# A change to a kernel

A Trainium2 kernel in Tile. Each change is traced through the code before it is run; then its result is given, and at the end why.

## The inputs

From the reference program:

~~~python
D_MODEL = 1024
BATCH = 1
SEQ = 256
DEPTH = 2
GRID_W = 64
HEAD_DIM = 64
A_Q_HEADS = 8
A_KV_HEADS = 2
ROPE_THETA = 10000.0
Q_BLOCK = 128
B_HEADS = 4
WIN_R = 8
WIN_C = 16
C_HEADS = 4
CONV_K = 5
GDN_CHUNK = 64
N_EXPERTS = 32
N_GROUPS = 8
TOP_K = 2
D_EXPERT = 512
DN_ALPHA = (2 * DEPTH) ** 0.25
DN_BETA = (8 * DEPTH) ** -0.25
A_Q_W = A_Q_HEADS * HEAD_DIM
A_KV_W = A_KV_HEADS * HEAD_DIM
B_W = B_HEADS * HEAD_DIM
C_W = C_HEADS * HEAD_DIM
IN_SPLITS = (A_Q_W, A_KV_W, A_KV_W,
             B_W, B_W, B_W,
             C_W, C_W, C_W, C_W,
             C_HEADS, C_HEADS, C_HEADS, C_HEADS,
             3 * D_MODEL)
IN_VALUE_BLOCKS = (2, 5, 8)
D_IN = sum(IN_SPLITS)
kernel_name = "hybrid_gqa_natten_gdn_moe_deepnorm"
F32 = jnp.float32
_drawn_inputs = setup_inputs
def setup_inputs(seed: int = 0) -> dict:
    key = jax.random.key(seed)
    ks = jax.random.split(key, 32)
    D = D_MODEL
    def nrm(k, shape, scale):
        return jax.random.normal(k, shape, F32) * scale
    col_scale = jnp.concatenate([
        jnp.full((n,), DN_BETA if i in IN_VALUE_BLOCKS else 1.0, F32)
        for i, n in enumerate(IN_SPLITS)]) * (D ** -0.5)
    dt = jnp.exp(jax.random.uniform(ks[8], (DEPTH, 2, C_HEADS), F32, math.log(1e-3), math.log(1e-1)))
    return {
        "x": nrm(ks[0], (BATCH, SEQ, D), 1.0),
        "ln0_g": 1.0 + nrm(ks[1], (D,), 0.01),
        "ln0_b": nrm(ks[2], (D,), 0.01),
        "w_in": jax.random.normal(ks[3], (DEPTH, D, D_IN), F32) * col_scale,
        "q_norm_g": 1.0 + nrm(ks[4], (DEPTH, HEAD_DIM), 0.01),
        "k_norm_g": 1.0 + nrm(ks[5], (DEPTH, HEAD_DIM), 0.01),
        "na_rpb": nrm(ks[6], (DEPTH, B_HEADS, 2 * WIN_R - 1, 2 * WIN_C - 1), 0.02),
        "conv_w": nrm(ks[7], (DEPTH, CONV_K, 3 * C_W), CONV_K ** -0.5),
        "A_log": jnp.log(jax.random.uniform(ks[9], (DEPTH, 2, C_HEADS), F32, 1.0, 16.0)),
        "dt_bias": dt + jnp.log(-jnp.expm1(-dt)),
        "gdn_norm_g": 1.0 + nrm(ks[10], (DEPTH, HEAD_DIM), 0.01),
        "w_branch_a": nrm(ks[11], (DEPTH, A_Q_W, D), A_Q_W ** -0.5),
        "w_branch_b": nrm(ks[12], (DEPTH, B_W, D), B_W ** -0.5),
        "w_branch_c": nrm(ks[13], (DEPTH, C_W, D), C_W ** -0.5),
        "w_out": nrm(ks[14], (DEPTH, D, D), DN_BETA * D ** -0.5),
        "ln1_g": 1.0 + nrm(ks[15], (DEPTH, D), 0.01),
        "ln1_b": nrm(ks[16], (DEPTH, D), 0.01),
        "w_router": nrm(ks[17], (D, N_EXPERTS), D ** -0.5),
        "router_bias": nrm(ks[18], (N_EXPERTS,), 0.01),
        "w1": nrm(ks[19], (DEPTH, N_EXPERTS, D, D_EXPERT), D ** -0.5),
        "w3": nrm(ks[20], (DEPTH, N_EXPERTS, D, D_EXPERT), DN_BETA * D ** -0.5),
        "w2": nrm(ks[21], (DEPTH, N_EXPERTS, D_EXPERT, D), DN_BETA * D_EXPERT ** -0.5),
        "ln2_g": 1.0 + nrm(ks[22], (DEPTH, D), 0.01),
        "ln2_b": nrm(ks[23], (DEPTH, D), 0.01),
    }
def setup_inputs(seed=0):
    import zlib
    import numpy as np
    out = dict(_drawn_inputs(seed))
    spreads = {}
    factors = {'ln0_g': 3.529,
     'ln0_b': 3.622,
     'q_norm_g': 8.0,
     'k_norm_g': 8.0,
     'na_rpb': 21.942,
     'gdn_norm_g': 8.0,
     'w_branch_a': 3.1,
     'ln1_g': 3.003,
     'ln1_b': 2.896,
     'ln2_g': 3.489,
     'ln2_b': 3.156}
    for name, (base, spread) in spreads.items():
        noise = np.random.default_rng([zlib.crc32(name.encode()), seed]).standard_normal(out[name].shape)
        drawn = base * np.exp(spread * noise) if base else spread * noise
        out[name] = __import__('jax').numpy.asarray(drawn.astype(out[name].dtype))
    for name, factor in factors.items():
        out[name] = (out[name] * factor).astype(out[name].dtype)
    return out
~~~

## The kernel

This version passes the check below. Parts that the changes do not touch are left out, as marked.

~~~python
import math
from contextlib import ExitStack, contextmanager
import numpy as np
import concourse.bass as bass
import concourse.tile as tile
from concourse import mybir
from concourse._compat import with_exitstack
F32 = mybir.dt.float32
F32R = mybir.dt.float32r
BF16 = mybir.dt.bfloat16
I32 = mybir.dt.int32
AF = mybir.ActivationFunctionType
OP = mybir.AluOpType
AX = mybir.AxisListType
PSUM = bass.MemoryType.PSUM
DRAM = bass.MemoryType.DRAM
D = 1024
S = 256
DEPTH = 2
NE = 32
NG = 8
F = 512
DIN = 5648
ALPHA = (2 * DEPTH) ** 0.25
NR = 15
NL = 7
NW = 4
NU = 4
AHEAD = 5
SPLIT = 3
EVERY = 12, 2
FREED = 1
PRI = 1000
SPRI = 400
XFREE = 'bqk'
RSPAWN, RLAG = "gc0", 7.52
POOL = (1, 2, 5, 13, 14, 15, 17, 18, 21, 23, 50, 62)
LAGS = {
# ... lines 39 to 44 left out
ORDER = ("ga0", "cqk", "cz", "cv", "akv", "aq", "ga1", "bqk", "bv", "gb0", "gb1", "gc0", "gc1")
CAP = 64
BIG = 1e30
TINY = 2.0 ** -126
CONST = {}
def _tie(n):
    i = np.arange(n)
    return np.where(i[None, :] < i[:, None], 0.0, TINY).reshape(1, n * n)
# ... lines 53 to 85 left out
    cols, at = [], 0
# ... lines 87 to 92 left out
_CONSTS = _consts()
KEPT = CONST["l2f"][0]
def bcast(ap, n=128):
    return bass.AP(tensor=ap.tensor, offset=ap.offset, ap=[[0, n]] + [list(x) for x in ap.ap])
@with_exitstack
def kernel_body(ctx: ExitStack, tc: tile.TileContext, a: dict, out: bass.AP):
    nc = tc.nc
    V, G, A, T, SP = nc.vector, nc.gpsimd, nc.scalar, nc.tensor, nc.sync
    cp = ctx.enter_context(tc.tile_pool(name="cp", bufs=1))
    ps = ctx.enter_context(tc.tile_pool(name="ps", bufs=1, space=PSUM))
    dr = ctx.enter_context(tc.tile_pool(name="dr", bufs=2, space=DRAM))
    scope, stacks = {}, {}
    def open_pool(side, name):
        if side in stacks:
            stacks.pop(side).close()
        stacks[side] = ExitStack()
        scope[side] = stacks[side].enter_context(
            tc.tile_pool(name=name + side[0], bufs=1, side=side, reuse_waits="tile"))
    @ctx.callback
    def close_pools():
        for side in ("right", "left"):
            stacks.pop(side).close()
    def pinned():
        return tc.manual_schedule(engines={mybir.EngineType.PE})
    def st(shape, tag, name, bufs=1, dt=F32, side="left"):
        return scope[side].tile(list(shape), dt, tag=tag, name=name, bufs=bufs)
    PLACES = {"X": {}, "B": {"big8": 1024, "cy1": 512, "cs0": 512}, "A": {"qTA": 1024, "gcs": 512, "cy0": 512},
# ... lines 120 to 128 left out
    BANKS = {"acc": 3, "one": 1, "s": 4}
    def bank(tag, name, shape=(128, 512)):
        return ps.tile(list(shape), F32, tag=tag, name=name, bufs=BANKS[tag])
    def tt(eng, o, x, y, op):
        return eng.tensor_tensor(out=o, in0=x, in1=y, op=op).ins
    def ts(eng, o, x, s1, op0, s2=None, op1=None):
        if op1 is None:
            eng.tensor_scalar(out=o, in0=x, scalar1=s1, scalar2=None, op0=op0)
        else:
            eng.tensor_scalar(out=o, in0=x, scalar1=s1, scalar2=s2, op0=op0, op1=op1)
    def stt(o, x, s, y, op0, op1):
        return V.scalar_tensor_tensor(out=o, in0=x, scalar=s, in1=y, op0=op0, op1=op1)
    clock = [0.0]
    def mm(o, l, r, start, stop):
        ins = T.matmul(o, l, r, start=start, stop=stop, skip_group_check=True).ins
        n = int(np.prod(r.shape[1:])) * (4 if r.dtype == F32 else 1)
        clock[0] += (0.66 if l.shape[-1] < 128 and n < 1024 else 1.0) * (n / 2400 + 0.015)
        return ins
    def tp(o, i):
        T.transpose(o, i, ident)
        clock[0] += 0.22
    def split(hi, lo, src, eng=V):
        return A.copy(hi, src).ins, eng.tensor_tensor(out=lo, in0=src, in1=hi.bitcast(F32), op=OP.subtract).ins
    def mm3(o, l, r, start, stop):
        (lh, ll), (rh, rl) = l, r
        mm(o, lh, rh, start, False)
        mm(o, lh, rl, False, False)
        mm(o, ll, rh, False, stop)
    cst = cp.tile([128, KEPT], F32, name="cst")
    def C(n):
        at, k = CONST[n]
        return cst[:, at:at + k] if at < KEPT else scope["cst"][:, at - KEPT:at - KEPT + k]
    def new_unit(x, name):
        return st((128, 1024), x, f"{x}_{name}", NW if x == "w" else NU, dt=F32 if x == "w" else F32R)
# ... lines 163 to 177 left out
    mhalf = cp.tile([128, 16], F32, name="mhalf")
    before, ones = (cp.tile([128, 128], BF16, name=n) for n in ("before", "ones"))
    rbias = cp.tile([128, NE], F32, name="rbias")
    h = cp.tile([128, 2, D], F32, name="h")
    hv = h.rearrange("p t (q k) -> p t k q", k=8)
    def rsqrt(o, x, scale, eps, n):
        with tc.high_priority(offset=PRI):
            ts(V, o, x, scale, OP.mult, eps, OP.add)
            return G.tensor_tensor(out=o, in0=o, in1=mhalf[:, :n], op=OP.pow)
    def bn(t, j, src=None):
        return V.bn_stats(out=scope["stats"][t][:, 6 * j:6 * j + 6],
                          in_=src[j] if src else h[:, t, j * 512:(j + 1) * 512]).ins
    def statistics(t, src=None, eps=1e-5, first=0):
        bs, mv = scope["stats"][t][:, :12], scope["stats"][t][:, 12:16]
        for j in range(first, 2):
            bn(t, j, src)
        V.bn_aggr(out=mv[:, 0:2], in_=bs)
        scope["rsqrt"] = rsqrt(mv[:, 2:3], mv[:, 1:2], 1.0, eps, 1)
        return mv
    def layernorm(t, gg, gb, src=None, eps=1e-5):
        normalise(t, gg, gb, statistics(t, src, eps), src)
    def centred(t, n, gg, mv, src=None):
        hs = h[:, t, n * 512:(n + 1) * 512]
        stt(hs, src[n] if src else hs, mv[:, 0:1], gg[:, n * 512:(n + 1) * 512], OP.subtract, OP.mult)
    def shifted(t, n, gb, mv):
        hs = h[:, t, n * 512:(n + 1) * 512]
        scope["normalised"] = stt(hs, hs, mv[:, 2:3], gb[:, n * 512:(n + 1) * 512], OP.mult, OP.add).ins
    def normalise(t, gg, gb, mv, src=None):
        for n in range(2):
            centred(t, n, gg, mv, src)
        for n in range(2):
            shifted(t, n, gb, mv)
    def stream(srcs, first, beside):
        loaded, ready = [], []
        def load():
            src, name = srcs[len(loaded)]
            k, n = src.shape[1:]
            w = (first.pop("w", None) or new_unit("w", name))[:, :k * n].rearrange("p (k f) -> p k f", k=k)
            SP.dma_start(w, src)
            loaded.append(w)
            beside(len(loaded))
        def cut():
            i = len(ready)
            w, name = loaded[i], srcs[i][1]
            k, n = w.shape[1:]
            u = [(first.pop(x, None) or new_unit(x, name))[:, :k * n].rearrange("p (k f) -> p k f", k=k)
                 for x in ("uh", "ul")]
            with tc.high_priority(offset=SPRI) if i >= SPLIT else ExitStack():
                made = split(u[0], u[1], w, G if i in POOL else V)
            ready.append(u)
            return made
        at = [0]
        def take():
            i = at[0]
            at[0] += 1
            for _ in range(2):
                while len(loaded) < min(len(srcs), i + AHEAD, len(ready) + NW):
                    load()
                while len(ready) < min(len(loaded), i + SPLIT):
                    cut()
            return ready[i]
# ... lines 239 to 241 left out
    def mixer(l, fetch, norm):
        gap, mix, gc, ym, units = scope["mixer"]
        sides, done = [], set()
        def spawn(name, gen, lag=0.0):
            sides.append([clock[0] + lag, name, gen, 0])
        def step(x):
            try:
                lag = next(x[2])
            except StopIteration:
                sides.remove(x)
                done.add(x[1])
                return
            if lag is None:
                lag = LAGS[x[1]][x[3]]
                x[3] += 1
            x[0] = clock[0] + lag
        def pump():
            for x in list(sides):
                if x[0] <= clock[0]:
                    step(x)
        def wait(name):
            while name not in done:
                x = min(sides, key=lambda x: x[0])
                clock[0] = max(clock[0], x[0])
                step(x)
        wi = a["w_in"][l]
        srcs = []
        def want(name, c0, w):
            for u in range(4):
                srcs.append((wi[256 * u:256 * u + 256, c0:c0 + w].rearrange("(k p) f -> p k f", p=128),
                             f"{name}{l}{u}"))
        COLS = {"cqk": (1536, 512), "cz": (2304, 272), "cv": (2048, 256), "akv": (512, 256), "aq": (0, 512),
# ... lines 274 to 279 left out
        NK = {"a": 4, "b": 2, "c": 2}
# ... lines 281 to 291 left out
        at = 0
# ... lines 293 to 306 left out
        def of(n, *shape):
            names = "abcd"[:len(shape)]
            w = where[n][:, :int(np.prod(shape))]
            if len(shape) == 1:
                return w
            return w.rearrange(f"p ({' '.join(names)}) -> p {' '.join(names)}", **dict(zip(names, shape)))
        def free(*gs):
            freed.update(gs)
            fetch_freed(FREED)
        def fetch_freed(n=NR):
            while n and places and places[0] in freed:
                places.pop(0)
                fetch()
                n -= 1
        take, cut = stream(srcs, units, lambda i: fetch_freed(int(len(srcs) - i >= EVERY[0] or i % EVERY[1] == 0)))
        def turn_in(t):
            ts_ = slice(t * 128, (t + 1) * 128)
            for j in range(2):
                b = bank("s", f"tp{l}{t}{j}")
                for k in range(4):
                    tp(b[:, k * 128:(k + 1) * 128], h[:, t, (4 * j + k) * 128:(4 * j + k + 1) * 128])
                bv = b.rearrange("p (k s) -> p k s", k=4)
                scope["turned"] = split(th[:, 4 * j:4 * j + 4, ts_], tl[:, 4 * j:4 * j + 4, ts_], bv)
# ... lines 330 to 344 left out
        def act(k, t=None):
            s = slice(0, S) if t is None else slice(t * 128, (t + 1) * 128)
            return th[:, k, s], tl[:, k, s]
        x8 = lambda ap: ap.rearrange("p (x d) -> p x d", d=64)
        first = scope["rsqrt"].ins
        cw, al, gn, wr = of("cw", 6, 5), of("al", 2, 8), of("gn", 3, 64), of("wr", 8, NE)
# ... lines 351 to 425 left out
        def chan(bs, uh, ul, u, k, m0, n):
            for m in range(n):
                c = slice((m0 + m) * 128, (m0 + m + 1) * 128)
                mm3(bs[m // 2][:, (m % 2) * S:(m % 2 + 1) * S], (uh[:, k, c], ul[:, k, c]),
                    act(2 * u + k), u == 0 and k == 0 and m % 2 == 0, u == 3 and k == 1)
# ... lines 431 to 475 left out
        def key_line(bs):
            for t in range(2):
                A.copy(vA[:, t], bs[t][:, 128:256])
                norm_rope(bs[t][:, :128], t, 2, 1, kA[:, t, :, 0], f"k{l}{t}")
                A.copy(kA[:, t, :, 1], kA[:, t, :, 0])
            yield
            b = bank("s", f"kTA{l}")
            for g_ in range(2):
                for t in range(2):
                    tp(b[:, g_ * 256 + t * 128:g_ * 256 + (t + 1) * 128], kA[:, t, g_].rearrange("p a d -> p (a d)"))
            A.copy(kT.rearrange("p g s -> p (g s)"), b)
# ... lines 487 to 499 left out
        def delta_line(vbank, zb):
# ... lines 501 to 516 left out
            def dh(ap8):
                return ap8.rearrange("p (d h) -> p d h", d=2)[:, :, None, :].to_broadcast([128, 2, 2, 4])
# ... lines 519 to 538 left out
            E = [E01[:, 0], E01[:, 1], E2m[:, 0]]
# ... lines 540 to 565 left out
            for i, (d, tri, lc) in enumerate(((0, "trif", "l2f"), (0, "strf", "l3f"), (1, "trib", "l2b"))):
                R = Rs[i]
# ... lines 568 to 630 left out
            Z = of("big7", 2, 8, 64)
# ... lines 632 to 655 left out
            d1 = dr.tile([16, 128, 16], F32, tag="d1", name=f"d1{l}")
# ... lines 657 to 671 left out
            d2 = dr.tile([2, 16, 128, 16], F32, tag="d2", name=f"d2{l}")
# ... lines 673 to 677 left out
            X = of("big5", 16, 64)
            Y = of("big6", 16, 64)
# ... lines 680 to 686 left out
            def mats(o, lt, rt):
                for x in range(8):
                    for c2 in range(2):
                        p0 = c2 * 64
                        mm(o[p0:p0 + 64, x * 64:x * 64 + 64], lt[p0:p0 + 64, x], rt[p0:p0 + 64, x], True, True)
# ... lines 692 to 734 left out
            def omm(l_, r_, t, c2, col, w):
                mm(ob[c2 * 64:c2 * 64 + 64, t * 256 + col:t * 256 + col + w], l_, r_, c2 not in started, True)
                started.add(c2)
# ... lines 738 to 815 left out
        def scores(heads, name):
            bs = [bank("s", f"s_{name}{hp}") for hp in range(2)]
            for t in range(2):
                for b, (q, k, _) in zip(bs, heads):
                    mm(b[:, t * 256:(t + 1) * 256], q[:, t * 128:(t + 1) * 128], k, True, True)
            return bs
# ... lines 822 to 836 left out
        def turn(pr, name):
            b = bank("s", f"pT_{name}")
            for kt in range(2):
                for t in range(2):
                    tp(b[:, kt * 256 + t * 128:kt * 256 + (t + 1) * 128], pr[:, t, kt * 128:(kt + 1) * 128])
            A.copy(pr.rearrange("p k s -> p (k s)"), b)
            return pr
        def values(br, m, pTs, vs):
            b = bank("s", f"o_{br}{l}{m}")
            for kt in range(2):
                for hp in range(2):
                    mm(b[hp * 64:hp * 64 + 64, :256], vs[hp][:, kt], pTs[hp][:, kt], kt == 0, kt == 1)
            split(yT[br][0][:, m], yT[br][1][:, m], b[:, :256])
# ... lines 850 to 867 left out
        def pair_a(m):
            g_ = m // 2
            return ([(qTA[p:p + 64, m], kT[p:p + 64, g_], None) for p in (0, 64)],
                    [vA[:, :, g_ * 64:g_ * 64 + 64]] * 2)
        bqk, vB = of("qA", 2, 2, S), of("kA", 2, 256)
        def pair_b(m):
            ub = of("ub", 2, 6, 64)
            with tc.issue_after(first):
                G.dma_start(ub, a["rpb"][l][:, 2 * m:2 * m + 2])
            def bias(i):
                return lambda t: ub[:, i, 2 - 2 * t:6 - 2 * t].rearrange("p a b -> p (a b)")
            return ([(bqk[p:p + 64, 0, m], bqk[p:p + 64, 1, m], bias(i)) for i, p in enumerate((0, 64))],
                    [vB[:, :, (2 * m + i) * 64:(2 * m + i) * 64 + 64] for i in range(2)])
        def attention_line():
            while not {"key", "query"} <= done:
                yield 1.0
            yield from attention("a", [lambda m=m: pair_a(m) for m in range(4)])
            while "b" not in done:
                yield 1.24
            yield from attention("b", [lambda m=m: pair_b(m) for m in range(2)])
            free("H")
        gth = {("a", n): mix[:, :, n * 512:(n + 1) * 512] for n in range(2)}
        def projections():
            for i, n in enumerate(ORDER):
# ... lines 892 to 895 left out
                if n == "cqk":
# ... lines 897 to 903 left out
                    conv(1, bs[1])
                elif n == "cz":
                    zb = [bank("acc", f"cz{l}{t}") for t in range(2)]
                    for u in range(4):
                        uh, ul = take()
                        for k in range(2):
                            for t in range(2):
                                mm3(zb[t][:, :272], act(2 * u + k, t), (uh[:, k], ul[:, k]),
                                    u == 0 and k == 0, u == 3 and k == 1)
                            yield
                elif n == "cv":
                    vbank = bank("acc", f"cv{l}")
                    for u in range(4):
# ... lines 917 to 920 left out
                    spawn("delta", delta_line(vbank, zb))
                elif n == "akv":
                    spawn("key", key_line((yield from token_major(n, 256))))
                elif n == "aq":
                    spawn("query", query_line((yield from token_major(n, 512))))
                elif n == "bqk":
                    bs = [bank("acc", f"bqk{l}{i}") for i in range(2)]
                    for u in range(4):
# ... lines 929 to 932 left out
                    for i in range(2):
                        A.copy(bqk[:, i].rearrange("p m s -> p (m s)"), bs[i])
                elif n == "bv":
                    bs = yield from token_major(n, 256)
                    for t in range(2):
# ... lines 938 to 949 left out
        def merge(br):
            nk = NK[br]
            w = 1024 // nk
            for u in range(nk):
                uh, ul = take()
                for t in range(2):
# ... lines 956 to 963 left out
                    if br != "a":
                        tt(G if br == "b" or t else V, mix[:, t, sl], mix[:, t, sl], x, OP.add)
                    if br == "c" and u == 1 and t == 0:
                        turn_mix(0)
                    yield
        def turn_mix(half):
            for k in (4 * half, 4 * half + 2):
                b = bank("s", f"tpm{l}{k}")
                for j in range(2):
                    for t in range(2):
                        tp(b[:, j * 256 + t * 128:j * 256 + (t + 1) * 128], mix[:, t, (k + j) * 128:(k + j + 1) * 128])
                bv = b.rearrange("p (k s) -> p k s", k=2)
                m = slice(k % 4, k % 4 + 2)
                A.mul(mh[half][:, m], bv, 0.5)
                stt(ml[half][:, m], bv, 0.5, mh[half][:, m].bitcast(F32), OP.mult, OP.subtract)
        def project():
            bs = [[bank("one" if t and n else "acc", f"wo{l}{t}{n}") for n in range(2)] for t in range(2)]
            def products(us, u, n, t):
                for k in range(2):
                    kk = 2 * u + k
                    tok = slice(t * 128, (t + 1) * 128)
                    mm3(bs[t][n], (mh[u // 2][:, kk % 4, tok], ml[u // 2][:, kk % 4, tok]), (us[0][:, k], us[1][:, k]), kk == 0, kk == 7)
            for u in range(2):
                for n in range(2):
                    us = take()
                    for t in range(2):
                        products(us, u, n, t)
                        yield
                    if u == 0 and n == 0:
                        turn_mix(1)
                        for i, name in enumerate(("ln1_g", "ln1_b")):
# ... lines 995 to 997 left out
            lgs = []
            fold = gap[:, :NE]
            V.tensor_reduce(out=fold, in_=ident.rearrange("p (j e) -> p e j", e=NE), axis=AX.X, op=OP.add)
            def residual(t, n):
                hs = h[:, t, n * 512:(n + 1) * 512]
                stt(hs, hs, ALPHA, bs[t][n], OP.mult, OP.add)
            def turn_out(t, j):
                b = bank("s", f"hx{l}{t}{j}")
                for k in range(4):
                    tp(b[:, k * 128:(k + 1) * 128], h[:, t, (4 * j + k) * 128:(4 * j + k + 1) * 128])
                A.copy(hx[:, t, 4 * j:4 * j + 4], b.rearrange("p (k s) -> p k s", k=4))
            def logits(t, j):
                if j == 0:
                    lgs.append(bank("s", f"lt{l}{t}"))
                for i in range(4):
                    mm(lgs[t][i * NE:(i + 1) * NE, :128], gwr[:, 4 * j + i], hx[:, t, 4 * j + i], j == 0, j == 1)
            def scaled(t, mv):
                part = gap[:, 64 + t * 128:192 + t * 128]
                copied = A.copy(part, lgs[t][:, :128]).ins
                lgs[t] = bank("s", f"lg{l}{t}")[:, :NE]
                scope["chosen"] = mm(lgs[t], part, fold, True, True)
                stt(lgs[t], lgs[t], mv[:, 2:3], bwr, OP.mult, OP.add)
                A.activation(lgs[t], lgs[t], AF.Exp, scale=-1.0)
                return copied
# ... lines 1022 to 1055 left out
            for i, op in ((0, OP.mult), (1, OP.add)):
                tt(G, hs, hs, mix[:, i, 512:], op)
            scope["logits"] = lgs
        spawn("attention", attention_line())
        for _ in projections():
# ... lines 1061 to 1065 left out
            if br == "c":
                wait("delta")
            for _ in merge(br):
                pump()
        for _ in project():
            pass
        fetch_freed()
    def fetcher(l):
        todo = []
        for e in range(NE + 1):
            if e < NE:
                for i in range(2):
                    for n in ("w1", "w3"):
                        todo.append((a[n][l][e].rearrange("(p k) f -> p k f", k=8)[:, 4 * i:4 * i + 4], f"{n}{l}{e}{i}"))
            if e:
                for i in range(2):
                    todo.append((a["w2"][l][e - 1][256 * i:256 * i + 256].rearrange("(p k) f -> p k f", k=2),
                                 f"w2{l}{e - 1}{i}"))
        got, at, lefts = [], [0], {}
        def left(j):
            return st((128, 2048), f"wl{j}", f"wl{l}{j}{len(got)}")
        def fetch(limit=NR):
            i = len(got)
            if i < min(limit, len(todo)):
                src, name = todo[i]
                right = i % (NR + NL) < NR
                j = i % (NR + NL) - NR
                w = st((128, 2048), "wr", name, NR, side="right") if right else lefts.pop(j, None) or left(j)
                w = w.rearrange("p (k f) -> p k f", k=src.shape[1])
                for k in [slice(0, None)] if i + 1 < len(todo) else [slice(0, 1), slice(1, 2)]:
                    SP.dma_start(w[:, k], src[:, k])
                got.append(w)
        def slab():
            at[0] += 1
            while len(got) < at[0]:
                fetch(at[0])
            return got[at[0] - 1]
        return fetch, slab, lambda js: lefts.update((j, left(j)) for j in js)
    def moe(l, fetch, slab, reserve):
        P, W, X, PT, ops, hid, hidT = {}, {}, {}, {}, {}, {}, {}
        new = {"P": lambda q: st((128, 2, 4, 64), "P", f"P{l}{q}", dt=F32R),
               "W": lambda p: st((128, 2, 2, 64), "W", f"W{l}{p}", 2),
               "PT": lambda p: st((128, 256), "PT", f"PT{l}{p}", dt=F32R),
               "hid": lambda e: st((128, 256), "hid", f"hid{l}{e}"),
               "hidT": lambda e: st((128, 2, 128), "hidT", f"hidT{l}{e}")}
        X[2] = st((128, 8, 2, 64), "xg", f"xg{l}2")
        W[0], W[1], P[0], PT[0] = (new[n](p) for n, p in (("W", 0), ("W", 1), ("P", 0), ("PT", 0)))
        rt = st((128, 288), "rt", f"rt{l}")
        scratch = st((128, 2048), "op", f"rs{l}")
        hid[0], hidT[0] = (new[n](0) for n in ("hid", "hidT"))
        fl = st((128, 1), "fl", f"fl{l}", dt=I32)
        reserve((1, 0, 2, 3))
        hs = [st((128, 2, 8, 128), n, f"{n}{l}", dt=F32R) for n in ("hh", "hl")]
        reserve((4, 5, 6))
        for _ in range(NL):
            fetch(NR + NL)
        def transpose_h(hx, t, name):
            for j in range(2):
                b = bank("s", f"{name}{t}{j}")
                for k in range(4):
                    for i in range(2):
                        mm(b[:, k * 128:(k + 1) * 128], hs[i][:, t, 4 * j + k].bitcast(F32), ident, i == 0, i == 1)
                A.copy(hx[:, 4 * j:4 * j + 4], b.rearrange("p (k s) -> p k s", k=4))
        pin = pinned()
        pin.__enter__()
        yb = [[bank("one" if t and n else "acc", f"my{l}{t}{n}") for n in range(2)] for t in range(2)]
        def start(t, n):
            mm(yb[t][n], ident, h[:, t, n * 512:(n + 1) * 512], True, False)
        with tc.issue_after(scope["chosen"]):
            start(0, 0)
            start(0, 1)
            start(1, 0)
            start(1, 1)
        for j in range(2):
            for t in range(2):
                k = slice(4 * j, 4 * j + 4)
                split(hs[0][:, t, k], hs[1][:, t, k], hv[:, t, k], G)
        comb, pos = (rt[:, 64 * i:64 * i + 64].rearrange("p (t e) -> p t e", t=2) for i in range(2))
        s, sel, loss = (scratch[:, 64 * i:64 * i + 64].rearrange("p (t e) -> p t e", t=2) for i in range(3))
        both = scratch[:, 192:224].bitcast(BF16).rearrange("p (t e) -> p t e", t=2)
        d4 = scratch[:, 256:512].rearrange("p (g i j) -> p g i j", i=4, j=4)
        d8 = scratch[:, 512:640].rearrange("p (t i j) -> p t i j", i=8, j=8)
        sm = rt[:, 128:].rearrange("p (a b) -> p a b", a=10)
        hi, lo = (sm[:, 2 * i:2 * i + 2].rearrange("p a b -> p (a b)").rearrange("p (x c) -> p x c", c=2)
                  for i in range(2))
        m1, ml, gs, ge = (sm[:, 4 + i] for i in range(4))
        r2 = sm[:, 8]
        slotw = r2[:, 12:14]
        for t in range(2):
            ts(V, s[:, t], scope["logits"][t], 1.0, OP.add)
        V.reciprocal(s, s)
        tt(V, sel, s, rbias[:, None, :].to_broadcast([128, 2, NE]), OP.add)
        gv = sel.rearrange("p t (g c) -> p (t g) c", c=4)
        pairs = lambda ap, n: (ap[:, :, None, :].to_broadcast([128, ap.shape[1], n, n]),
                               ap[:, :, :, None].to_broadcast([128, ap.shape[1], n, n]))
        tie = lambda d, n: C("tie").rearrange("p (i j) -> p i j", j=8)[:, None, :n, :n].to_broadcast([128, d.shape[1], n, n])
        tt(V, hi, gv[:, :, 0::2], gv[:, :, 1::2], OP.max)
        tt(V, lo, gv[:, :, 0::2], gv[:, :, 1::2], OP.add)
        tt(V, m1, hi[:, :, 0], hi[:, :, 1], OP.add)
        tt(V, ml, lo[:, :, 0], lo[:, :, 1], OP.max)
        tt(V, gs, m1, ml, OP.max)
        tt(V, d4, *pairs(gv, 4), OP.subtract)
        tt(V, d8, *pairs(gs.rearrange("p (t g) -> p t g", t=2), 8), OP.subtract)
        beaten = tt(V, d8, d8, tie(d8, 8), OP.is_ge)
        V.tensor_reduce(out=ge.rearrange("p (t g) -> p t g", t=2), in_=d8, axis=AX.X, op=OP.max)
        with tc.issue_after(beaten):
            tt(V, d4, d4, tie(d4, 4), OP.is_ge)
        V.tensor_reduce(out=loss.rearrange("p t (g c) -> p (t g) c", c=4), in_=d4, axis=AX.X, op=OP.add)
        stt(both.rearrange("p t (g c) -> p (t g) c", c=4), loss.rearrange("p t (g c) -> p (t g) c", c=4), 1.5,
            ge[:, :, None].to_broadcast([128, 16, 4]), OP.is_lt, OP.is_gt)
        b = bank("s", f"rk{l}")
        mm(b[:, 0:32], before, both[:, 0], True, True)
        mm(b[:, 32:64], ones, both[:, 0], True, False)
        mm(b[:, 32:64], before, both[:, 1], False, True)
        mm(b[:, 64:96], ones, both[:, 0], True, False)
        ranked = mm(b[:, 64:96], ones, both[:, 1], False, True)
        rkv = b[:, 0:64].rearrange("p (t e) -> p t e", t=2)
        stt(pos, rkv, 1.0, both, OP.add, OP.mult)
        pin.__exit__(None, None, None)
        def general():
            flag = nc.values_load(fl[0:1, 0:1], min_val=0, max_val=S)
            with tc.If(flag > CAP):
                hy = st((128, 8, 128), "xg", f"hy{l}")
                w = st((128, 2, 256), "P", f"ow{l}")
                u = st((128, 256), "hid", f"ou{l}")
                over = sm[:, 9, 0:1]
                with tc.For_i(0, NE) as e:
                    def part(n, i):
                        view = "o (k p) f -> p (o k) f" if n == "w2" else "o (p k) f -> p (o k) f"
                        src = a[n][l][bass.ds(e, 1)].rearrange(view, p=128)
                        per = src.shape[2] // 256
                        G.dma_start(w[:, i % 2], src[:, i // per, i % per * 256:i % per * 256 + 256])
                        return w[:, i % 2]
                    for t in range(2):
                        stt(over, pos[:, t, bass.ds(e, 1)], CAP + 0.5, comb[:, t, bass.ds(e, 1)], OP.is_gt, OP.mult)
                        transpose_h(hy, t, f"hy{l}")
                        b1, b3 = (bank("s", f"o{i}{l}{t}") for i in (1, 3))
                        for b, n in ((b1, "w1"), (b3, "w3")):
                            for i in range(16):
                                mm(b[:, i % 2 * 256:i % 2 * 256 + 256], hy[:, i // 2], part(n, i), i == 0, i > 13)
                        for half in range(2):
                            f = slice(half * 256, half * 256 + 256)
                            A.activation(u, b1[:, f], AF.Tanh, scale=0.5)
                            stt(u, u, 1.0, b1[:, f], OP.add, OP.mult)
                            stt(u, u, over, b3[:, f], OP.mult, OP.mult)
                            bt = bank("s", f"ot{l}{t}{half}")
                            for k in range(2):
                                tp(bt[:, k * 128:(k + 1) * 128], u[:, k * 128:(k + 1) * 128])
                            A.copy(u, bt[:, :256])
                            for i in range(8):
                                k, n = i // 4, i % 4
                                mm(yb[t][n // 2][:, n % 2 * 256:n % 2 * 256 + 256], u[:, k * 128:(k + 1) * 128],
                                   part("w2", 8 * half + i), False, False)
        def select(q):
            P[q] = P.get(q) or new["P"](q)
            for t in range(2):
                tt(V, P[q][:, t], pos[:, t, 4 * q:4 * q + 4][:, :, None].to_broadcast([128, 4, 64]),
                   C("slot")[:, None, :].to_broadcast([128, 4, 64]), OP.is_equal)
        def weigh(p):
            W[p] = W.get(p) or new["W"](p)
            for t in range(2):
                tt(G, W[p][:, t], P[p // 2][:, t, p % 2 * 2:p % 2 * 2 + 2].bitcast(F32),
                   comb[:, t, 2 * p:2 * p + 2][:, :, None].to_broadcast([128, 2, 64]), OP.mult)
        def place(p):
            if p % 3 < 2:
                return h[:, p % 3].rearrange("p (k e s) -> p k e s", k=8, e=2)
            return st((128, 8, 2, 64), "xg", f"xg{l}{p}")
        def gather(q, k0):
            for p in (2 * q, 2 * q + 1):
                X[p] = X.get(p) or place(p)
            b = bank("s", f"xg{l}{q}{k0}")
            for k in range(2):
                for i in range(2):
                    for t in range(2):
                        mm(b[:, k * 256:(k + 1) * 256], hs[i][:, t, k0 + k], P[q][:, t].rearrange("p e s -> p (e s)"),
                           k == 0 and t == 0 and i == 0, k == 1 and t == 1 and i == 1)
            bv = b.rearrange("p (k x e s) -> p k x e s", k=2, x=2, e=2)
            for x in range(2):
                (A.copy if x else V.tensor_copy)(X[2 * q + x][:, k0:k0 + 2], bv[:, :, x])
        def transpose_P(p):
            b = bank("s", f"PT{l}{p}")
            for t in range(2):
                tp(b[:, t * 128:(t + 1) * 128], W[p][:, t].rearrange("p e s -> p (e s)"))
            PT[p] = PT.get(p) or new["PT"](p)
            V.tensor_reduce(out=slotw[:, p % 2:p % 2 + 1], in_=b[:, :256], axis=AX.X, op=OP.max)
            ts(V, PT[p], b[:, :256], 0.0, OP.is_gt)
        def up(e):
            b = bank("s", f"h13{l}{e}")
            for half in range(2):
                if e == 0 and half:
                    gather(0, 4)
                    gather(0, 6)
                for i in range(2):
                    w = slab()
                    for k in range(4):
                        for hf in range(2):
                            mm(b[hf * 64:hf * 64 + 64, i * 256:(i + 1) * 256],
                               X[e // 2][:, 4 * half + k, e % 2], w[:, k, hf * 256:(hf + 1) * 256],
                               k == 0 and half == 0 and i == 0, k == 3 and half == 1)
            u = hid[e] = hid.get(e) or new["hid"](e)
            A.activation(u, b[:, :256], AF.Tanh, scale=0.5)
            stt(u, u, 1.0, b[:, :256], OP.add, OP.mult)
            scope["last"] = [tt(V, u, u, b[:, 256:], OP.mult)]
        def transpose_hid(e):
            b = bank("s", f"hT{l}{e}")
            for j in range(2):
                tp(b[:, j * 128:(j + 1) * 128], hid[e][:, j::2])
            hidT[e] = hidT.get(e) or new["hidT"](e)
            scope["last"].append(A.copy(hidT[e].rearrange("p j s -> p (j s)"), b[:, :256]).ins)
        def down(e):
            bs = [bank("s", f"mo{l}{e}{n}") for n in range(1 + (e == NE - 1))]
            bs = [bs[0], bs[-1]]
            for hf in range(2):
                w2 = slab()
                for j in range(2):
                    for n in range(2):
                        mm(bs[n][n * 64:n * 64 + 64], hidT[e][:, j, hf * 64:hf * 64 + 64],
                           w2[:, j, n * 512:(n + 1) * 512], hf == 0 and j == 0, hf == 1 and j == 1)
            p = e // 2
            if e % 2 == 0:
                ops[p] = st((128, 2, 1024), "op", f"op{l}{p}", dt=F32R)
            q = slice(e % 2 * 64, e % 2 * 64 + 64)
            w = slotw[q, p % 2:p % 2 + 1]
            for n in range(2):
                src, (hi, lo) = bs[n][n * 64:n * 64 + 64], (ops[p][q, i, n * 512:(n + 1) * 512] for i in range(2))
                A.activation(hi, src, AF.Copy, scale=w)
                stt(lo, src, w, hi.bitcast(F32), OP.mult, OP.subtract)
        def combine(p):
            for t in range(2):
                for n in range(2):
                    for i in range(2):
                        mm(yb[t][n], PT[p][:, t * 128:(t + 1) * 128], ops[p][:, i, n * 512:(n + 1) * 512],
                           False, i == 1 and p == NE // 2 - 1)
        def expert_step(e):
            q = e // 4 + 1
            more = e < NE and q < NE // 4
            if e < NE:
                if more and e % 4 == 1:
                    select(q)
                if e % 2 == 0 and e:
                    weigh(e // 2)
                up(e)
            if e:
                down(e - 1)
            if more and e % 4 > 1:
                for k0 in (0, 2):
                    gather(q, e % 4 // 3 * 4 + k0)
            if e < NE:
                transpose_hid(e)
            if e and e % 2 == 0:
                combine(e // 2 - 1)
                if e < NE:
                    transpose_P(e // 2)
        with pinned():
            select(0)
            tt(V, comb, s, both, OP.mult)
            V.tensor_reduce(out=r2[:, 8:10], in_=comb, axis=AX.X, op=OP.add)
            V.reciprocal(r2[:, 8:10], r2[:, 8:10])
            tt(V, comb, comb, r2[:, 8:10][:, :, None].to_broadcast([128, 2, NE]), OP.mult)
            ts(V, comb, comb, 0.5 / ALPHA, OP.mult)
            weigh(0)
            V.tensor_reduce(out=r2[:, 10:11], in_=b[:, 64:96], axis=AX.X, op=OP.max)
            V.tensor_copy(fl, r2[:, 10:11])
            gather(0, 0)
            gather(0, 2)
            transpose_P(0)
            for e in range(12):
                expert_step(e)
        general()
        with pinned():
            for e in range(12, NE + 1):
                expert_step(e)
        scope["stats"] = [sm[:, t] for t in range(2)]
        def norm(t, gains):
            layernorm(t, *gains, yb[t], 1e-5 / ALPHA ** 2)
        return norm
    SP.dma_start(h[:, 0], a["x"][0][0:128])
    G.memset(mhalf, -0.5)
    open_pool("right", "w")
    norm = lambda t, gains: layernorm(t, *gains)
    for l in range(DEPTH):
        gains = open_mixer(l)
# ... lines 1348 to 1353 left out
        else:
            SP.dma_start(gains[0], bcast(a["ln2_g"][l - 1]))
            SP.dma_start(gains[1], bcast(a["ln2_b"][l - 1]))
        fetch, slab, reserve = fetcher(l)
        with pinned():
            mixer(l, fetch, lambda t: norm(t, gains))
        open_pool("left", f"e{l}")
        norm = moe(l, fetch, slab, reserve)
    gains = st((128, 2, D), "hh", f"gains{l}")
    gains = [gains[:, 0], gains[:, 1]]
    G.dma_start(gains[0], bcast(a["ln2_g"][l]))
# ... lines 1365 to 1368 left out
_OUTS = [((1, 256, 1024), "float32")]
def _bias_layout(rpb):
# ... lines 1371 to 1374 left out
    dc = np.clip(k[None, :] - q[:, None] + 15, 0, 30)
    got = np.full((DEPTH, 2, 64, 4, 6, 64), -BIG, np.float32)
    for j in range(2):
        for m in range(6):
            dr_ = m + 1 - 3 - j + 7
            for hh in range(4):
                got[:, j, :, hh, m] = np.where(inside[None], rpb[:, hh, dr_][:, dc], np.float32(-BIG))
    return got.reshape(DEPTH, 128, 4, 6, 64)
def kernel(**inputs):
    import concourse.bacc as _bacc
    import concourse.tile as _tile
    from concourse.bass_utils import run_bass_kernel_spmd as _run
    ins = {n: np.ascontiguousarray(v) for n, v in inputs.items()}
    ins["rpb"] = _bias_layout(ins.pop("na_rpb"))
    ins["conv_w"] = np.ascontiguousarray(
        ins["conv_w"].reshape(DEPTH, 5, 6, 128).transpose(0, 3, 2, 1))
# ... lines 1391 to 1393 left out
    for n, v in ins.items():
        arrays[f"in_{n}_dram"] = v
        aps[n] = nc.dram_tensor(f"in_{n}_dram", v.shape, mybir.dt.from_np(v.dtype), kind="ExternalInput").ap()
    (shape, dtype), = _OUTS
    out = nc.dram_tensor("out_0_dram", shape, mybir.dt.from_np(np.dtype(dtype)), kind="ExternalOutput").ap()
# ... lines 1399 to 1403 left out
~~~

## The check

Each version is built for the chip and then run in the instruction-level simulator with its race detector on. The run must end, and the outputs must be finite and agree with the reference within bounds. A version can fail by a data race, a semaphore race, a deadlock, NaN or inf, wrong values, a read of memory that it has not written, or a refusal by the build. The simulator fills memory that was never written with NaN and refuses most reads of bytes that still belong to an earlier tile. Tile gives a tile its slot at its first write; tiles of one tag take their slots in the order in which the code first writes them, while other ready work may be reordered; a deadlock over slots is found when the kernel is built.

## Change 1, to the kernel above

~~~diff
--- before.py
+++ after.py
@@ -1081,44 +1081,52 @@
                 for i in range(2):
                     todo.append((a["w2"][l][e - 1][256 * i:256 * i + 256].rearrange("(p k) f -> p k f", k=2),
                                  f"w2{l}{e - 1}{i}"))
+        todo.insert(NR, todo.pop(0))
         got, at, lefts = [], [0], {}
         def left(j):
-            return st((128, 2048), f"wl{j}", f"wl{l}{j}{len(got)}")
+            return st((128, 2048), j if j == "op" else f"wl{j}", f"wl{l}{j}{len(got)}")
         def fetch(limit=NR):
             i = len(got)
             if i < min(limit, len(todo)):
                 src, name = todo[i]
-                right = i % (NR + NL) < NR
-                j = i % (NR + NL) - NR
-                w = st((128, 2048), "wr", name, NR, side="right") if right else lefts.pop(j, None) or left(j)
+                j = (i if i < NR else i - 1) % (NR + NL) - NR
+                if i == NR:
+                    w = lefts.pop("op", None) or left("op")
+                elif j < 0:
+                    w = st((128, 2048), "wr", name, NR, side="right")
+                else:
+                    w = lefts.pop(j, None) or left(j)
                 w = w.rearrange("p (k f) -> p k f", k=src.shape[1])
                 for k in [slice(0, None)] if i + 1 < len(todo) else [slice(0, 1), slice(1, 2)]:
                     SP.dma_start(w[:, k], src[:, k])
                 got.append(w)
         def slab():
+            i = at[0]
             at[0] += 1
-            while len(got) < at[0]:
-                fetch(at[0])
-            return got[at[0] - 1]
+            while len(got) <= max(i, NR):
+                fetch(i + 1)
+            return got[NR if i == 0 else i - 1 if i <= NR else i]
         return fetch, slab, lambda js: lefts.update((j, left(j)) for j in js)
     def moe(l, fetch, slab, reserve):
         P, W, X, PT, ops, hid, hidT = {}, {}, {}, {}, {}, {}, {}
         new = {"P": lambda q: st((128, 2, 4, 64), "P", f"P{l}{q}", dt=F32R),
-               "W": lambda p: st((128, 2, 2, 64), "W", f"W{l}{p}", 2),
+               "W": lambda p: st((128, 2, 2, 64), "W", f"W{l}{p}"),
                "PT": lambda p: st((128, 256), "PT", f"PT{l}{p}", dt=F32R),
                "hid": lambda e: st((128, 256), "hid", f"hid{l}{e}"),
                "hidT": lambda e: st((128, 2, 128), "hidT", f"hidT{l}{e}")}
         X[2] = st((128, 8, 2, 64), "xg", f"xg{l}2")
-        W[0], W[1], P[0], PT[0] = (new[n](p) for n, p in (("W", 0), ("W", 1), ("P", 0), ("PT", 0)))
+        W[0], PT[0], P[0] = (new[n](0) for n in ("W", "PT", "P"))
+        part_h = lambda n: st((128, 2, 8, 128), n, f"{n}{l}", dt=F32R)
+        hs = [part_h("hh")]
         rt = st((128, 288), "rt", f"rt{l}")
-        scratch = st((128, 2048), "op", f"rs{l}")
-        hid[0], hidT[0] = (new[n](0) for n in ("hid", "hidT"))
+        scratch = [st((128, n), x, f"rs{x}{l}") for x, n in (("hid", 256), ("hidT", 256), ("sc", 128))]
         fl = st((128, 1), "fl", f"fl{l}", dt=I32)
-        reserve((1, 0, 2, 3))
-        hs = [st((128, 2, 8, 128), n, f"{n}{l}", dt=F32R) for n in ("hh", "hl")]
-        reserve((4, 5, 6))
-        for _ in range(NL):
-            fetch(NR + NL)
+        scope["pad"] = st((128, 96), "pad", f"pad{l}")
+        reserve(("op", 0, 1, 2))
+        hs.append(part_h("hl"))
+        reserve((3, 4, 5, 6))
+        for _ in range(NL + 1):
+            fetch(NR + NL + 1)
         def transpose_h(hx, t, name):
             for j in range(2):
                 b = bank("s", f"{name}{t}{j}")
@@ -1141,10 +1149,10 @@
                 k = slice(4 * j, 4 * j + 4)
                 split(hs[0][:, t, k], hs[1][:, t, k], hv[:, t, k], G)
         comb, pos = (rt[:, 64 * i:64 * i + 64].rearrange("p (t e) -> p t e", t=2) for i in range(2))
-        s, sel, loss = (scratch[:, 64 * i:64 * i + 64].rearrange("p (t e) -> p t e", t=2) for i in range(3))
-        both = scratch[:, 192:224].bitcast(BF16).rearrange("p (t e) -> p t e", t=2)
-        d4 = scratch[:, 256:512].rearrange("p (g i j) -> p g i j", i=4, j=4)
-        d8 = scratch[:, 512:640].rearrange("p (t i j) -> p t i j", i=8, j=8)
+        s, sel, loss = (scratch[0][:, 64 * i:64 * i + 64].rearrange("p (t e) -> p t e", t=2) for i in range(3))
+        both = scratch[0][:, 192:224].bitcast(BF16).rearrange("p (t e) -> p t e", t=2)
+        d4 = scratch[1].rearrange("p (g i j) -> p g i j", i=4, j=4)
+        d8 = scratch[2].rearrange("p (t i j) -> p t i j", i=8, j=8)
         sm = rt[:, 128:].rearrange("p (a b) -> p a b", a=10)
         hi, lo = (sm[:, 2 * i:2 * i + 2].rearrange("p a b -> p (a b)").rearrange("p (x c) -> p x c", c=2)
                   for i in range(2))
@@ -1305,6 +1313,9 @@
                 if e % 2 == 0 and e:
                     weigh(e // 2)
                 up(e)
+            if e % 2 and e > 1:
+                combine((e - 3) // 2)
+                transpose_P(e // 2)
             if e:
                 down(e - 1)
             if more and e % 4 > 1:
@@ -1312,10 +1323,8 @@
                     gather(q, e % 4 // 3 * 4 + k0)
             if e < NE:
                 transpose_hid(e)
-            if e and e % 2 == 0:
+            if e == NE:
                 combine(e // 2 - 1)
-                if e < NE:
-                    transpose_P(e // 2)
         with pinned():
             select(0)
             tt(V, comb, s, both, OP.mult)
~~~

### Trace

1. The diff, in order.
 - `fetcher`: `todo.insert(NR, todo.pop(0))` moves the first w1 half to index 15. `left` accepts "op" as a tag. `fetch` puts index 15 in tag "op" and shifts later indices by one. `slab` maps use order back.
 - `moe` allocations: tag "W" goes from 2 slots to 1, and `W[1]` is no longer made early. `scratch` leaves "op" for tags "hid", "hidT" and a new "sc". A "pad" tile is added. `reserve` calls change, and 8 fetches replace 7.
 - Routing views: `s, sel, loss, both` are in scratch[0], `d4` in scratch[1], `d8` in scratch[2].
 - `expert_step`: `combine` and `transpose_P` move from the end of even steps to odd steps, between `up` and `down`. The last `combine` stays at e = 32.

2. Does the slab order still match? After the move, got[0..14] hold original items 1..15, got[15] holds item 0, and got[16] holds item 16. `slab` returns got[15] for i = 0, got[i-1] for 1..15 and got[i] after that. Trips: i = 1 gives got[0], original 1; i = 15 gives got[14], original 15; i = 16 gives got[16]. The mapping is exact.

3. Slots of the fetches. Index 14 gives j = -1, right side. Index 15 goes to "op". Index 16 gives 15 % 22 - 15 = 0, and index 22 gives 6, all popped from `lefts`. Index 23 gives 22 % 22 - 15 = -15, right side again, over got[0], which `up(0)` has read. Index 38 gives wl0 again, over slab 16, used long before slab 38.

4. Can `slab` spin? For i = 0 it needs len(got) > 15, yet `fetch(1)` adds nothing. The 8 calls `fetch(NR + NL + 1)` come first, so at least 8 fetches from the mixer suffice. The list `places` is left out; its calls are limited by NR = 15. For i = 23, `fetch(24)` adds exactly index 23. No failure is visible.

5. Tag "op". The slab 0 tile is read only in `up(0)`, i = 0 of half 0. `ops[0]` is first written in `down(0)`, at e = 1, after those PE reads. Both are 2048 fp32 per partition, so the size agrees.

6. The scratch views. scratch[0] has 256 floats: 3 × 64 plus 32 for `both` (64 bf16) ends at 224. `d4` needs 16·4·4 = 256 and gets 256. `d8` needs 2·8·8 = 128 and gets 128. The last read of `s` and `both` is `tt(V, comb, s, both, OP.mult)`, before `up(0)` first writes hid[0]. `d4` is last read by the `loss` reduction, before `transpose_hid(0)`. Each view is written before it is read, under the same names.

7. Space: W gives back 128·2·4 = 1024 bytes per partition; "sc" takes 512 and "pad" 384. The total shrinks by 128 bytes. "pad" is neither written nor read, so no NaN can come from it.

8. Moved `combine` and `transpose_P`. At e = 3: combine(0), transpose_P(1), then down(2). At e = 31: combine(14), transpose_P(15), down(30). At e = 32: down(31), combine(15). All 16 pairs are combined once. `PT[p]` is written after combine(p-1) has read the single PT slot. `ops[p]` is first written in down(2p), after combine(p-1). `slotw` column p % 2 is written by transpose_P(p) before down(2p) reads it in the same step. The values are right.

9. Does one "W" slot suffice in ordinary steps? weigh(1) needs transpose_P(0), which precedes e = 0. But "P" also has one slot, and `select(1)` at e = 1 replaces P[0], which `weigh(1)`, written at e = 2, still reads. So weigh(1) must run ahead of select(1); it sits on GpSimd, which is not pinned, so it can. At e = 5, `select(2)` needs P[1] free, hence weigh(3), hence W[2] free, hence transpose_P(2), which is at e = 5 on PE. gather(2, 0) follows at the end of e = 6. The chain runs forward in PE order. At e = 9, select(3) needs weigh(5), which needs transpose_P(4) at e = 9, ahead of gather(3, 0) at e = 10. This closes too.

10. What happens at `general()`, between e = 11 and e = 12? It makes `w = st((128, 2, 256), "P", f"ow{l}")`, in the single "P" slot. The previous tile there is P[3], from `select(3)` at e = 9. Its readers include weigh(6) and weigh(7), since `P[p // 2]` is P[3] for both; they are written at e = 12 and e = 14, after the If. So "ow" can be written only once weigh(6) and weigh(7) have run, hoisted above the If.

11. Before the change this is possible. With two W slots, weigh(6) takes W[4]'s slot, freed by transpose_P(4) at e = 8, and weigh(7) takes W[5]'s, freed by transpose_P(5) at e = 10. Both frees precede the If. Neither reads anything the If writes: the If writes `over`, its own tiles and banks, and `yb`, while weigh reads P and `comb`.

12. With one slot, weigh(6) waits for transpose_P(5), at e = 11, still before the If. weigh(7) waits for W[6] to be released, and W[6] is read by transpose_P(6), at e = 13, after the If.

13. Could transpose_P(6) also move ahead of the If? It is a PE transpose in the second `with pinned():` block, so PE keeps code order there. Ahead of it at e = 13 stands combine(5), which accumulates into `yb`. The If also accumulates there: `mm(yb[t][n // 2][...], ..., part("w2", ...), False, False)`. combine(5) therefore follows the If. A second tie: hid[12] shares the one "hid" slot with "ou", which is first written earlier in the code, so transpose_hid(12), at e = 12, also needs the If done.

14. The cycle: the first write of "ow" waits for P[3]'s release; that waits for weigh(7); that waits for W[6]'s release; that waits for transpose_P(6); that follows combine(5) on PE; that waits for the If containing "ow". Whether the branch is taken at run time does not matter, because the slot has to be assigned to the block's instructions when they are scheduled.

15. Remaining places. The "s" banks rotate in a different order, but each is evacuated by instructions that depend only on earlier PE work. In the last steps there is no such If: select(7) at e = 25 needs weigh(13), which needs transpose_P(12) at e = 25, before gather(7, 0) at e = 26. The only closed loop is at step 14.

16. Weighing: the weight order, scratch views, space and combine schedule hold. The one-slot W removes the lookahead that let weigh(7) free P[3] ahead of the If. This circular slot wait is independent of timing, so the forecast is a deadlock over slots found while building, before any value is computed.

Verdict before the run: it deadlocks (chance of passing: 10 in 100).

### Result

The version deadlocked.

~~~text
DeadlockException: Deadlock detected!
Tile W07_4263 (needed by I-4264, InstTensorTensor from kernel.py::133) is waiting for a slot of tag 'W' of pool 'e0l' (bufs=1); all of that tag's slots are held by W06_4108.
Tile ow0_3826 (needed by I-3824, BassTileConditionalBlock from kernel.py::1195) is waiting for a slot of tag 'P' of pool 'e0l' (bufs=1); all of that tag's slots are held by P03_3528.
Tile w20140_4416 (needed by I-4417, InstDMACopy from kernel.py::1101) is waiting for a slot of tag 'wr' of pool 'wr' (bufs=15); all of that tag's slots are held by w10120_4112, w10121_4132, w10130_4182, w10131_4202, w10151_4377, w20110_4157, w20111_4163, w20120_4241, w20121_4247, w30120_4122, w30121_4142, w30130_4192, w30131_4212, w30150_4367, w30151_4387.
Tile wl00104_4593 (needed by I-4594, InstDMACopy from kernel.py::1101) is waiting for a slot of tag 'wl0' of pool 'e0l' (bufs=1); all of that tag's slots are held by wl0082_4267.
Tile wl01105_4599 (needed by I-4600, InstDMACopy from kernel.py::1101) is waiting for a slot of tag 'wl1' of pool 'e0l' (bufs=1); all of that tag's slots are held by wl0183_4277.
Tile wl02106_4619 (needed by I-4620, InstDMACopy from kernel.py::1101) is waiting for a slot of tag 'wl2' of pool 'e0l' (bufs=1); all of that tag's slots are held by wl0284_4287.
Tile wl03107_4629 (needed by I-4630, InstDMACopy from kernel.py::1101) is waiting for a slot of tag 'wl3' of pool 'e0l' (bufs=1); all of that tag's slots are held by wl0385_4297.
Tile wl04108_4639 (needed by I-4640, InstDMACopy from kernel.py::1101) is waiting for a slot of tag 'wl4' of pool 'e0l' (bufs=1); all of that tag's slots are held by wl0486_4312.
Tile wl05109_4649 (needed by I-4650, InstDMACopy from kernel.py::1101) is waiting for a slot of tag 'wl5' of pool 'e0l' (bufs=1); all of that tag's slots are held by wl0587_4318.
[cut]
~~~

## Trying a fix

Step 14 found this. W07 waits on tag "W", held by W06; ow0, needed by the conditional block, waits on tag "P", held by P03, which weigh(7) must still read. The block's buffer has to leave "P"; "W" is free there, after transpose_P(5). The message is cut.

~~~diff
--- before.py
+++ after.py
@@ -1195,5 +1195,5 @@
             with tc.If(flag > CAP):
                 hy = st((128, 8, 128), "xg", f"hy{l}")
-                w = st((128, 2, 256), "P", f"ow{l}")
+                w = st((128, 1, 256), "W", f"ow{l}")
                 u = st((128, 256), "hid", f"ou{l}")
                 over = sm[:, 9, 0:1]
@@ -1203,6 +1203,6 @@
                         src = a[n][l][bass.ds(e, 1)].rearrange(view, p=128)
                         per = src.shape[2] // 256
-                        G.dma_start(w[:, i % 2], src[:, i // per, i % per * 256:i % per * 256 + 256])
-                        return w[:, i % 2]
+                        G.dma_start(w[:, 0], src[:, i // per, i % per * 256:i % per * 256 + 256])
+                        return w[:, 0]
                     for t in range(2):
                         stt(over, pos[:, t, bass.ds(e, 1)], CAP + 0.5, comb[:, t, bass.ds(e, 1)], OP.is_gt, OP.mult)
~~~

"ow" now waits only for W[5], whose last reader transpose_P(5) stands at e = 11. weigh(6) follows the If, transpose_P(6) at e = 13 releases W[6], and weigh(7) then frees P[3] for select(4), ahead of gather(4, 0). "ow" needs 256 floats, exactly a "W" slot, so space is unchanged. One buffer makes each load wait for the preceding matmul, a tracked dependency. The remaining risk is a later fault in the second layer or the left-out mixer lines. Chance of passing: 82 in 100.

The patched version passed the check.

The run confirms that "ow" in tag "W" breaks the slot cycle and that no later fault follows in the simulator; the patched version was not run on a chip. The patch cures the fault. It gives up the block's second buffer, so a load can no longer overlap the preceding matmul, and weigh(6) can no longer run ahead of the If. The buffer did not have to leave "P" for the cycle to open: with two "W" slots, weigh(6) and weigh(7) could take the slots freed at e = 9 and e = 11, ahead of the If. That costs 1024 bytes per partition and was not tried.

## Why change 1 failed

Everything that a conditional block must claim has to be released by work that can precede the block. The rule comes from the code and from the message, which names the block itself as waiting. Before change 1 the second "W" slot protected these lines: weigh(7) took the slot that transpose_P(5) freed at e = 10, so it could run ahead of the If.

On a chip. The build stops while the instructions are being ordered, so no program exists and nothing reaches a chip.

The trace in hindsight. The forecast was right. Steps 10 to 14 decided it and hold, and the message prints the same two links. The saving in step 7 recounts as well: 1024 bytes given back against 512 + 384 leave 128. Step 4 rests partly on `places`, whose lines are left out. The message settles that the slot is claimed for the block while instructions are ordered. The patched version keeps the slab order, the scratch views and the moved `combine`, which supports steps 2, 6 and 8.

To carry over. When a change lowers the slot count of a tag or moves a reader of its tiles, list each tile that a conditional block must claim and the readers that have to release it. Check that those readers can still get their own output slots from work that precedes the block.
